# A change to a kernel

A Trainium2 kernel in Tile. Each change is traced through the code before it is run; then its result is given, and at the end why.

## The reference

~~~python
import math
import jax, jax.numpy as jnp
from jax import lax
import numpy as np
D_MODEL = 1024
BATCH = 1
SEQ = 512
DEPTH = 2
DEC_BATCH = 8
DEC_SEQ = 4
PAST_LEN = 4096
PAGE_SIZE = 128
N_RET_HEADS = 4
HD_QK = 128
HD_V = 256
D_RET_QK = N_RET_HEADS * HD_QK
D_RET_V = N_RET_HEADS * HD_V
D_CONV = 1024
CONV_W = 3
D_FF = 2816
CHUNK = 128
ROPE_BASE = 10000.0
NORM_EPS = 1e-6
N_NORMS = 6
IN_SIZES = (D_RET_QK, D_RET_QK, D_RET_V, D_RET_V, D_CONV, D_CONV, D_CONV, 2 * D_MODEL)
N_IN = sum(IN_SIZES)
kernel_name = "retention_shortconv_gated_hybrid_step"
def rmsnorm(x, g):
    xf = x.astype(jnp.float32)
    y = xf * lax.rsqrt(jnp.mean(xf * xf, axis=-1, keepdims=True) + NORM_EPS)
    return (y * g.astype(jnp.float32)).astype(x.dtype)
def head_rmsnorm(x):
    xf = x.astype(jnp.float32)
    return (xf * lax.rsqrt(jnp.mean(xf * xf, axis=-1, keepdims=True) + NORM_EPS)).astype(x.dtype)
def swiglu(x, w_up, w_down):
    gate, up = jnp.split(x @ w_up, 2, axis=-1)
    return (jax.nn.silu(gate) * up) @ w_down
def rotary(x, pos):
    d = x.shape[-1]
    half = d // 2
    inv_freq = ROPE_BASE ** (-(jnp.arange(half, dtype=jnp.float32) * 2.0 / d))
    ang = pos.astype(jnp.float32)[:, None] * inv_freq[None, :]
    cos = jnp.cos(ang)[None, :, None, :]
    sin = jnp.sin(ang)[None, :, None, :]
    xf = x.astype(jnp.float32)
    x1, x2 = xf[..., :half], xf[..., half:]
    return jnp.concatenate([x1 * cos - x2 * sin, x2 * cos + x1 * sin], axis=-1).astype(x.dtype)
def log_gammas():
    gam = 1.0 - jnp.exp(jnp.linspace(math.log(1.0 / 32), math.log(1.0 / 512), N_RET_HEADS, dtype=jnp.float32))
    return jnp.log(gam)
def retention(q, k, v, s0):
    B, T, H, _ = q.shape
    C = math.gcd(T, CHUNK)
    n = T // C
    lg = log_gammas()
    idx = jnp.arange(C, dtype=jnp.float32)
    diff = idx[:, None] - idx[None, :]
    dmat = jnp.where(diff[None] >= 0, jnp.exp(jnp.maximum(diff, 0.0)[None] * lg[:, None, None]), 0.0)
    xi = jnp.exp((idx[:, None] + 1.0) * lg[None, :])[None, :, :, None]
    zeta = jnp.exp((C - 1.0 - idx)[:, None] * lg[None, :])[None, :, :, None]
    g_chunk = jnp.exp(C * lg)[None, :, None, None]
    def to_chunks(t):
        return t.astype(jnp.float32).reshape(B, n, C, H, t.shape[-1]).transpose(1, 0, 2, 3, 4)
    def step(s, blk):
        qc, kc, vc = blk
        scores = jnp.einsum('bihd,bjhd->bhij', qc, kc) * dmat[None]
        inner = jnp.einsum('bhij,bjhe->bihe', scores, vc)
        cross = jnp.einsum('bihd,bhde->bihe', qc, s) * xi
        s_new = g_chunk * s + jnp.einsum('bjhd,bjhe->bhde', kc * zeta, vc)
        return s_new, inner + cross
    s_fin, o = lax.scan(step, s0.astype(jnp.float32), (to_chunks(q), to_chunks(k), to_chunks(v)))
    o = o.transpose(1, 0, 2, 3, 4).reshape(B, T, H, HD_V)
    return o.astype(v.dtype), s_fin.astype(s0.dtype)
def short_conv(a, buf, w):
    T = a.shape[1]
    full = jnp.concatenate([buf.astype(a.dtype), a], axis=1)
    z = sum(w[i] * full[:, i:i + T] for i in range(CONV_W))
    return z, full[:, -(CONV_W - 1):]
def mixer(u, pos, s0, buf0, w_in, conv_w, w_ret_out, w_conv_out, w_o):
    B, T, _ = u.shape
    proj = u @ w_in
    cuts = [int(c) for c in np.cumsum(IN_SIZES)[:-1]]
    q, k, v, g, bg, cg, xc, gates = jnp.split(proj, cuts, axis=-1)
    q = rotary(q.reshape(B, T, N_RET_HEADS, HD_QK), pos)
    k = rotary(k.reshape(B, T, N_RET_HEADS, HD_QK), pos) * (HD_QK ** -0.5)
    v = v.reshape(B, T, N_RET_HEADS, HD_V)
    o, s_new = retention(q, k, v, s0)
    o = head_rmsnorm(o).reshape(B, T, D_RET_V)
    o_ret = (jax.nn.silu(g) * o) @ w_ret_out
    z, buf_new = short_conv(cg * xc, buf0, conv_w)
    o_conv = (bg * z) @ w_conv_out
    gate_r, gate_c = jnp.split(jax.nn.sigmoid(gates), 2, axis=-1)
    merged = gate_r * o_ret + gate_c * o_conv
    return merged @ w_o, s_new, buf_new
def layer(x, pos, s0, buf0, norms, w_ffn1_up, w_ffn1_down, w_in, conv_w, w_ret_out, w_conv_out, w_o,
          w_ffn2_up, w_ffn2_down):
    h = x + 0.5 * rmsnorm(swiglu(rmsnorm(x, norms[0]), w_ffn1_up, w_ffn1_down), norms[1])
    m, s_new, buf_new = mixer(rmsnorm(h, norms[2]), pos, s0, buf0, w_in, conv_w, w_ret_out, w_conv_out, w_o)
    h = h + rmsnorm(m, norms[3])
    h = h + 0.5 * rmsnorm(swiglu(rmsnorm(h, norms[4]), w_ffn2_up, w_ffn2_down), norms[5])
    return h, s_new, buf_new
def setup_inputs(seed: int = 0) -> dict:
    key = jax.random.key(seed)
    ks = jax.random.split(key, 16)
    f32 = jnp.float32
    def nrm(k, shape, scale):
        return jax.random.normal(k, shape, f32) * scale
    return {
        "x_prompt": nrm(ks[0], (BATCH, SEQ, D_MODEL), 1.0),
        "x_sample": nrm(ks[1], (DEC_BATCH, DEC_SEQ, D_MODEL), 1.0),
        "state_ret": nrm(ks[2], (DEPTH, DEC_BATCH, N_RET_HEADS, HD_QK, HD_V), 1.0),
        "state_conv": nrm(ks[3], (DEPTH, DEC_BATCH, CONV_W - 1, D_CONV), 0.5),
        "norms": 1.0 + nrm(ks[4], (DEPTH, N_NORMS, D_MODEL), 0.05),
        "w_ffn1_up": nrm(ks[5], (DEPTH, D_MODEL, 2 * D_FF), D_MODEL ** -0.5),
        "w_ffn1_down": nrm(ks[6], (DEPTH, D_FF, D_MODEL), D_FF ** -0.5),
        "w_in": nrm(ks[7], (DEPTH, D_MODEL, N_IN), D_MODEL ** -0.5),
        "conv_w": nrm(ks[8], (DEPTH, CONV_W, D_CONV), CONV_W ** -0.5),
        "w_ret_out": nrm(ks[9], (DEPTH, D_RET_V, D_MODEL), D_RET_V ** -0.5),
        "w_conv_out": nrm(ks[10], (DEPTH, D_CONV, D_MODEL), D_CONV ** -0.5),
        "w_o": nrm(ks[11], (DEPTH, D_MODEL, D_MODEL), D_MODEL ** -0.5),
        "w_ffn2_up": nrm(ks[12], (DEPTH, D_MODEL, 2 * D_FF), D_MODEL ** -0.5),
        "w_ffn2_down": nrm(ks[13], (DEPTH, D_FF, D_MODEL), D_FF ** -0.5),
    }
def reference(x_prompt, x_sample, state_ret, state_conv, norms, w_ffn1_up, w_ffn1_down, w_in, conv_w,
              w_ret_out, w_conv_out, w_o, w_ffn2_up, w_ffn2_down):
    pos_p = jnp.arange(SEQ, dtype=jnp.int32)
    pos_s = PAST_LEN + jnp.arange(DEC_SEQ, dtype=jnp.int32)
    yp, ys = x_prompt, x_sample
    sp_list, bp_list, ss_list, bs_list = [], [], [], []
    for l in range(DEPTH):
        params = (norms[l], w_ffn1_up[l], w_ffn1_down[l], w_in[l], conv_w[l], w_ret_out[l], w_conv_out[l],
                  w_o[l], w_ffn2_up[l], w_ffn2_down[l])
        s0_p = jnp.zeros((BATCH, N_RET_HEADS, HD_QK, HD_V), x_prompt.dtype)
        b0_p = jnp.zeros((BATCH, CONV_W - 1, D_CONV), x_prompt.dtype)
        yp, sp, bp = layer(yp, pos_p, s0_p, b0_p, *params)
        ys, ss, bs = layer(ys, pos_s, state_ret[l], state_conv[l], *params)
        sp_list.append(sp); bp_list.append(bp); ss_list.append(ss); bs_list.append(bs)
    ret_state_prompt = jnp.stack(sp_list)
    conv_state_prompt = jnp.stack(bp_list)
    ret_state_sample = jnp.stack(ss_list)
    conv_state_sample = jnp.stack(bs_list)
    return (yp, ys, ret_state_prompt, conv_state_prompt, ret_state_sample, conv_state_sample)
_drawn_inputs = setup_inputs
def setup_inputs(seed=0):
    import zlib
    import numpy as np
    out = dict(_drawn_inputs(seed))
    spreads = {}
    factors = {}
    for name, (base, spread) in spreads.items():
        noise = np.random.default_rng([zlib.crc32(name.encode()), seed]).standard_normal(out[name].shape)
        drawn = base * np.exp(spread * noise) if base else spread * noise
        out[name] = __import__('jax').numpy.asarray(drawn.astype(out[name].dtype))
    for name, factor in factors.items():
        out[name] = (out[name] * factor).astype(out[name].dtype)
    return out
~~~

## The kernel

This version passes the check below. Parts that the changes do not touch are left out, as marked.

~~~python
import math
from contextlib import ExitStack
import numpy as np
import concourse.bass as bass
import concourse.tile as tile
from concourse import mybir
F32 = mybir.dt.float32
F32R = mybir.dt.float32r
AF = mybir.ActivationFunctionType
ALU = mybir.AluOpType
DM = 1024
SEQ = 512
DEPTH = 2
NB = 8
TS = 4
NS = NB * TS
NT = SEQ + NS
HALF = NT // 2
# ... lines 19 to 21 left out
DV = 256
DFF = 2816
P = 128
KT = DM // P
FT = DFF // P
PARTS = [(0, 8), (8, 15), (15, 22)]
# ... lines 28 to 42 stand in the diff
    return np.log(gam.astype(np.float64)).astype(np.float32)
def f32exp(x):
    return np.exp(x.astype(np.float32).astype(np.float64)).astype(np.float32)
def constant_table():
    c = np.zeros((P, C_END), np.float32)
    half = DQK // 2
# ... lines 49 to 52 left out
    c[:half, C_COS:C_COS + NT] = cos
    c[half:, C_COS:C_COS + NT] = cos
    c[:half, C_SIN:C_SIN + NT] = sin
    c[half:, C_SIN:C_SIN + NT] = -sin
    lg = log_gammas()
    idx = np.arange(P, dtype=np.float32)
    for h in range(NH):
        c[:, C_XI + h * P:C_XI + (h + 1) * P] = f32exp((idx + 1) * lg[h])[None, :]
        diff = idx[None, :] - idx[:, None]
        c[:, C_DM + h * P:C_DM + (h + 1) * P] = np.where(diff >= 0, f32exp(np.maximum(diff, 0) * lg[h]), 0)
        c[:, C_ZETA + h] = f32exp((P - 1 - idx) * lg[h])
        c[:, C_ZS + h * TS:C_ZS + (h + 1) * TS] = f32exp((TS - 1 - idx[:TS]) * lg[h])[None, :]
        row, col = np.arange(P) % NS, np.arange(NS)
        d = (col[None, :] % TS - row[:, None] % TS).astype(np.float32)
# ... lines 67 to 73 stand in the diff
    for b in range(NB):
        c[:, C_MB + b] = (np.arange(P) % NS) // TS == b
    c[:, C_NEG] = -((np.arange(P) // NS) % 2)
    return c
class Job:
    def __init__(self, w, mv, evac, before=None, after=None):
        self.w, self.mv, self.evac, self.before, self.after = w, mv, evac, before, after
class Trunk:
    def __init__(self, ctx, tc, a):
        self.tc, self.nc, self.a = tc, tc.nc, a
        self.cp = ctx.enter_context(tc.tile_pool(name="const", bufs=1))
        self.up = ctx.enter_context(tc.tile_pool(name="act", bufs=U_BUFS))
        self.tp = ctx.enter_context(tc.tile_pool(name="tmp", bufs=T_BUFS))
        self.wp = ctx.enter_context(tc.tile_pool(name="wts", bufs=1))
        self.pp = ctx.enter_context(tc.tile_pool(name="psum", bufs=1, space=bass.MemoryType.PSUM))
        self.uid = 0
        self.jobs = []
        self.n_loaded = self.n_prepped = 0
        self.raw, self.hl = {}, {}
        self.side = []
        self.clock = self.side_at = 0.0
    def name(self, s):
        self.uid += 1
        return f"{s}_{self.uid}"
    def u(self, s, dt=F32, shape=None):
        return self.up.tile(shape or [P, NT], dt, tag="u", name=self.name(s))
# ... lines 100 to 108 stand in the diff
        return slice(half * HALF, (half + 1) * HALF)
    def load(self, upto):
        while self.n_loaded < min(upto, len(self.jobs)):
            w = self.jobs[self.n_loaded].w
            n = w.shape[1]
            r = self.wp.tile([P, 1024], F32, tag="raw", bufs=RAW_BUFS, name=self.name("raw"))
# ... lines 115 to 121 stand in the diff
            r, n = self.raw.pop(i)
# ... lines 123 to 129 stand in the diff
    def mm(self, ps, w, x, start, stop):
        self.nc.tensor.matmul(out=ps[:, :HALF], lhsT=w, rhs=x, start=start, stop=stop)
    def step(self, i, k, nk, mv, banks):
        hi, lo = self.hl[i]
        ks = slice(k * P, (k + 1) * P)
        xh, xl = mv
        for half, ps in banks:
            self.mm(ps, hi[:, ks], xh[:, self.hs(half)], k == 0, False)
            self.mm(ps, hi[:, ks], xl[:, self.hs(half)], False, False)
        for half, ps in banks:
            self.mm(ps, lo[:, ks], xh[:, self.hs(half)], False, k == nk - 1)
        self.clock += 3 * len(banks) * 0.1157
    def run(self, i):
        j = self.jobs[i]
        self.prep(i + 1 + LOOK)
        if j.before:
            j.before()
        mv = j.mv()
        banks = [(0, self.ps()), (1, self.ps())]
        for k, m in enumerate(mv):
# ... lines 150 to 163 stand in the diff
            return
# ... lines 165 to 180 stand in the diff
        nc.scalar.activation(out=q, in_=y, func=AF.Square)
        nc.vector.scalar_tensor_tensor(out=q, in0=ps[:, :HALF], scalar=-0.5 / d, in1=q, op0=ALU.mult, op1=ALU.mult)
        nc.vector.scalar_tensor_tensor(out=out[:, self.hs(half)], in0=q, scalar=1.5, in1=y, op0=ALU.add, op1=ALU.mult)
    def split(self, hi, lo, x, sl):
        self.nc.scalar.activation(out=hi[:, sl], in_=x[:, sl], func=AF.Copy)
# ... lines 186 to 196 stand in the diff
        up, down = a["w_up"], a["w_down"]
        jobs = []
        ph["y"] = {}
        for pi, (p0, p1) in enumerate(PARTS):
            hh = {}
            def pair(i, hh=hh):
                st = {}
                def mv():
                    return list(zip(ph["xh"], ph["xl"]))
# ... lines 206 to 222 stand in the diff
            def dn(m, pi=pi, p0=p0, p1=p1, hh=hh):
                last = pi == len(PARTS) - 1
                def mv():
                    return [hh[i] for i in range(p0, p1)]
                def ev(half, ps):
                    s = self.hs(half)
                    if pi == 0:
                        if half == 0:
                            ph["y"][m] = self.u("y")
                        nc.scalar.activation(out=ph["y"][m][:, s], in_=ps[:, :HALF], func=AF.Copy)
                    else:
                        y = ph["y"][m][:, s]
                        nc.vector.tensor_tensor(out=y, in0=ps[:, :HALF], in1=y, op=ALU.add)
                        if last:
                            self.y_stats(ph, m, half)
                return Job(down[l, n, m, :, p0 * P:p1 * P], mv, ev)
            jobs += [dn(m) for m in range(KT)]
        return jobs
# ... lines 241 to 247 stand in the diff
        w = a["w_in"]
        jobs = []
        ret, rhl, bz, bzhl, rm, mhl = {}, {}, {}, {}, {}, {}
        ph["y"] = {}
        ph["ret"] = ret
        def mv():
            return list(zip(ph["xh"], ph["xl"]))
        def rot(half, ps, dst, s):
            sl = self.hs(half)
            t = self.t("rot")
            d = dst[:, sl]
            cr, sr = ph["cosr"], ph["sinr"]
            nc.vector.scalar_tensor_tensor(out=d, in0=ps[:, :HALF], scalar=s, in1=cr[:, sl], op0=ALU.mult, op1=ALU.mult)
            for o, i in ((slice(64, 128), slice(0, 64)), (slice(0, 64), slice(64, 128))):
                nc.vector.scalar_tensor_tensor(out=t[o, :], in0=ps[i, :HALF], scalar=s, in1=sr[i, sl],
                                               op0=ALU.mult, op1=ALU.mult)
            nc.vector.tensor_tensor(out=d, in0=d, in1=t, op=ALU.add)
        def head(h):
            st = {"h": h, "v": {}, "sg": {}}
            def ev_q(half, ps):
                if half == 0:
                    st["q"] = self.u("q")
                rot(half, ps, st["q"], 1.0)
            def ev_k(half, ps):
                if half == 0:
                    st["k"] = self.u("k")
                rot(half, ps, st["k"], QK_SCALE)
            def ev_v(e):
                def ev(half, ps):
                    if half == 0:
                        st["v"][e] = self.u("v")
# ... lines 279 to 296 left out
        def conv(f):
            st = {}
            def ev_cg(half, ps):
                t = st[half] = self.t("cg")
                nc.vector.tensor_tensor(out=t, in0=ps[:, :HALF], in1=ph["r2"][:, self.hs(half)], op=ALU.mult)
            def ev_xc(half, ps):
                if half == 0:
                    A = st["A"] = self.u("A")
                    S = st["S"] = self.tp.tile([P, NB, 6], F32, tag="as", bufs=2, name=self.name("as"))
                    nc.gpsimd.memset(A[:, 0:2], 0.0)
                    nc.gpsimd.tensor_copy(S[:, :, 0:2], ph["sc"][:, f])
                A, S = st["A"], st["S"]
# ... lines 309 to 312 left out
                if half == 1:
# ... lines 314 to 317 left out
                    cw = [self.cw[:, (l * 3 + i) * KT + f:(l * 3 + i) * KT + f + 1] for i in range(3)]
# ... lines 319 to 327 left out
            def ev_bg(half, ps):
                s = self.hs(half)
                t = self.t("bg")
                nc.vector.tensor_tensor(out=t, in0=ps[:, :HALF], in1=ph["r"][:, s], op=ALU.mult)
                nc.vector.tensor_tensor(out=st["z"][:, s], in0=st["z"][:, s], in1=t, op=ALU.mult)
                if half == 1:
                    bz[f] = st["z"]
                    if f >= 3:
                        split_bz(f)
            return [Job(w[l, I_CG + f], mv, ev_cg), Job(w[l, I_XC + f], mv, ev_xc), Job(w[l, I_BG + f], mv, ev_bg)]
        def split_bz(f):
            bzhl[f] = (self.u("bh", F32R), self.u("bl", F32R))
            self.split(*bzhl[f], bz.pop(f), slice(0, NT))
        def split_ret(f):
            rhl[f] = (self.u("rh", F32R), self.u("rl", F32R))
            self.split(*rhl[f], ret.pop(f), slice(0, NT))
        def out_pair(m, wi, wo, hl, last):
            st = {}
            def ev_gate(half, ps):
                if half == 0:
                    st["g"] = self.u("gate")
                s = self.hs(half)
                g = st["g"][:, s]
                nc.vector.tensor_tensor(out=g, in0=ps[:, :HALF], in1=ph["r"][:, s], op=ALU.mult)
                nc.scalar.activation(out=g, in_=g, func=AF.Sigmoid)
            def ev_out(half, ps):
                s = self.hs(half)
                g = st["g"][:, s]
                nc.vector.tensor_tensor(out=g, in0=ps[:, :HALF], in1=g, op=ALU.mult)
# ... lines 357 to 367 stand in the diff
                split_ret(f)
# ... lines 369 to 374 stand in the diff
                    ph["y"][m] = self.u("y")
                nc.scalar.activation(out=ph["y"][m][:, self.hs(half)], in_=ps[:, :HALF], func=AF.Copy)
                self.y_stats(ph, m, half)
            return Job(a["w_o"][l, m], lambda: [mhl[f] for f in range(KT)], ev)
        def out_states():
# ... lines 380 to 387 stand in the diff
        jobs[first].before = ready_ret
        first = len(jobs)
        for f in range(3, KT):
            jobs += conv(f)
        jobs[first].before = ready_conv
# ... lines 393 to 403 stand in the diff
    def mix_tables(self, ph, half):
        nc, s = self.nc, self.hs(half)
# ... lines 406 to 412 stand in the diff
        q, k, v, sg = st["q"], st["k"], st["v"], st["sg"]
        ident = self.c(C_ID, P)
        gam4 = float(self.g_sample[h])
        gamc = float(self.g_chunk[h])
        S = slice(SEQ, NT)
# ... lines 418 to 420 left out
        def every_b(at):
            return self.c(at, TS).unsqueeze(1).to_broadcast([P, NB, TS])
        kz, qx = self.tp.tile([P, NS], F32, tag="s", bufs=4, name=self.name("kz")), None
        nc.vector.tensor_tensor(out=bj(kz), in0=bj(k[:, S]), in1=every_b(C_ZS + h * TS), op=ALU.mult)
# ... lines 425 to 428 left out
        nc.vector.tensor_tensor(out=k4[:, :, 1], in0=kb, in1=k4[:, :, 0].bitcast(F32), op=ALU.subtract)
        for e in range(2):
# ... lines 431 to 433 left out
            nc.vector.tensor_tensor(out=v4[:, 1], in0=vb, in1=v4[:, 0].bitcast(F32), op=ALU.subtract)
        kr = self.u("kr")
        nc.vector.tensor_copy(kr[:, 0:128].rearrange("p (i t) -> p i t", i=4), k[:, S].unsqueeze(1).to_broadcast([P, 4, NS]))
        qx = self.tp.tile([P, NS], F32, tag="s", bufs=4, name=self.name("qx"))
        nc.vector.tensor_tensor(out=bj(qx), in0=bj(q[:, S]), in1=every_b(C_XI + h * P), op=ALU.mult)
        qm = self.qm.rearrange("p (b c) -> p b c", c=P + TS)
        nc.vector.tensor_copy(qm[:, :, 0:TS], bj(qx))
        nc.vector.tensor_tensor(out=qm[:, :, NS:NS + TS], in0=bj(qx), in1=qm[:, :, 0:TS].bitcast(F32), op=ALU.subtract)
# ... lines 442 to 444 left out
        def split_state(g):
            hi, lo = d["hl", g] = self.u("s0h", F32R, [P, 2, DV]), self.u("s0l", F32R, [P, 2, DV])
# ... lines 447 to 450 left out
        def s_transposes():
# ... lines 452 to 464 left out
        def s_scores():
# ... lines 466 to 476 left out
        def s_group(g):
            px, py = self.misc(), self.misc()
            hi, lo = d.pop(("hl", g))
            n = 0
            for b in range(2):
                lhsT = self.qm[:, (2 * g + b) * P:(2 * g + b + 1) * P]
                for x in (hi, lo):
                    nc.tensor.matmul(out=px[:, :DV], lhsT=lhsT, rhs=x[:, b], start=n == 0, stop=n == 3 and g != 0)
                    n += 1
            if g == 0:
                nc.tensor.matmul(out=px[:, :DV], lhsT=self.l1, rhs=d["v4"][:, :DV], start=False, stop=True)
            for b in range(2):
                nc.tensor.matmul(out=py[:, b * DV:(b + 1) * DV], lhsT=d["kb", g // 2][:, (2 * g + b) % 4],
                                 rhs=d["v4"][:, :DV], start=True, stop=True)
            self.clock += 0.7
            oc = d["oc"][:64, :DV]
            if g == 0:
                nc.scalar.activation(out=oc, in_=px[:64, :DV], func=AF.Copy)
            else:
                nc.vector.tensor_tensor(out=oc, in0=px[:64, :DV], in1=oc, op=ALU.add)
            s0 = d.pop(("s0", g))
            flat = s0.rearrange("p b e -> p (b e)")
            nc.vector.scalar_tensor_tensor(out=flat, in0=flat, scalar=gam4, in1=py, op0=ALU.mult, op1=ALU.add)
            nc.gpsimd.dma_start(out=a["ret_s"][l, 2 * g:2 * g + 2, h].rearrange("b d e -> d b e"), in_=s0)
            if g + 2 < 4:
                load_state(g + 2)
            if g + 1 < 4:
                split_state(g + 1)
            if g == 1:
                k_masks(1)
        def p_tk():
# ... lines 508 to 513 left out
        def p_tv(i):
            ps = self.misc()
            for c in range(2):
                for e in range(2):
                    at = (2 * i + c) * P
                    nc.tensor.transpose(ps[:, (2 * c + e) * P:(2 * c + e + 1) * P], v[e][:, at:at + P], ident)
            self.clock += 0.44
            d["vn", i] = self.u("vn")
            nc.scalar.activation(out=d["vn", i][:, :SEQ], in_=ps, func=AF.Copy)
        def p_scores():
# ... lines 524 to 536 left out
        def vn(c, e0, e1):
            at = (c % 2) * DV
# ... lines 539 to 541 left out
        def p_states(i):
            ps = self.misc()
            for c in (2 * i, 2 * i + 1):
                nc.tensor.matmul(out=ps[:, (c % 2) * DV:(c % 2 + 1) * DV], lhsT=d["kn"][:, c * P:(c + 1) * P],
                                 rhs=vn(c, 0, DV), start=True, stop=True)
            self.clock += 0.87
            d["S", i] = self.u("S")
            for c in (2 * i, 2 * i + 1):
                u = ps[:, (c % 2) * DV:(c % 2 + 1) * DV]
                if c == 0:
                    nc.vector.tensor_copy(state(1), u)
                else:
                    nc.vector.scalar_tensor_tensor(out=state(c + 1), in0=state(c), scalar=gamc, in1=u,
                                                   op0=ALU.mult, op1=ALU.add)
            if i == 1:
                nc.gpsimd.dma_start(out=a["ret_p"][l, h], in_=state(4))
        def p_out(e):
            ps = self.misc()
            for c in range(4):
                cs = slice(c * P, (c + 1) * P)
                nc.tensor.matmul(out=ps[:, cs], lhsT=vn(c, e * P, (e + 1) * P), rhs=d["sc"][:, cs],
                                 start=True, stop=c == 0)
                if c:
                    nc.tensor.matmul(out=ps[:, cs], lhsT=state(c)[:, e * P:(e + 1) * P], rhs=d["qx"][:, cs],
                                     start=False, stop=True)
            self.clock += 1.52
            d["o", e] = self.u("o")
            nc.scalar.activation(out=d["o", e][:, :SEQ], in_=ps, func=AF.Copy)
        def s_out():
            ps = self.misc()
            for e in range(2):
                nc.tensor.matmul(out=ps[:, e * P:(e + 1) * P], lhsT=d["oc"][:64, e * P:(e + 1) * P],
                                 rhs=self.c(C_SEL, P, 64), start=True, stop=True)
            self.clock += 0.44
            d["acc"] = self.u("hacc")
            q1 = self.u("hsq")
            for e in range(2):
                nc.scalar.activation(out=d["o", e][:, S], in_=ps[:, e * P:e * P + NS], func=AF.Copy)
            nc.scalar.activation(out=d["acc"], in_=d["o", 0], func=AF.Square)
            nc.scalar.activation(out=q1, in_=d["o", 1], func=AF.Square)
            nc.vector.scalar_tensor_tensor(out=d["acc"], in0=q1, scalar=EPS * DV / P, in1=d["acc"],
                                           op0=ALU.add, op1=ALU.add)
            for e in range(2):
                nc.gpsimd.tensor_tensor(out=sg[e], in0=d["o", e], in1=sg[e], op=ALU.mult)
        def h_norm():
            rh = self.u("rh")
            for half in range(2):
                self.rstd(d["acc"], half, rh, DV)
            for e in range(2):
                nc.vector.tensor_tensor(out=sg[e], in0=sg[e], in1=rh, op=ALU.mult)
# ... lines 592 to 681 stand in the diff
        self.g_chunk = f32exp(np.float32(P) * lg)
        self.g_sample = f32exp(np.float32(TS) * lg)
        self.const = self.cp.tile([P, C_END], F32, tag="ct", name="ct")
        self.par = self.cp.tile([P, DEPTH * 6 * KT], F32, tag="par", name="par")
        self.cw = self.cp.tile([P, DEPTH * 3 * KT], F32, tag="cw", name="cw")
# ... lines 687 to 707 stand in the diff
        for ph in phases:
# ... lines 709 to 731 stand in the diff
    w = w.reshape(*b, k // P, P, m // P, P)
    n = len(b)
    return np.ascontiguousarray(w.transpose(*range(n), n + 2, n + 1, n, n + 3)).reshape(*b, m // P, P, k)
def kernel(**inputs):
    import concourse.bacc as bacc
    from concourse.bass_utils import run_bass_kernel_spmd
    i = {n: np.asarray(v) for n, v in inputs.items()}
    x = np.concatenate([i["x_prompt"].reshape(SEQ, DM), i["x_sample"].reshape(NS, DM)], 0)
    arrays = {
        "x": np.ascontiguousarray(x.T).reshape(KT, P, NT),
        "state_ret": np.ascontiguousarray(i["state_ret"]),
        "state_conv": np.ascontiguousarray(
            i["state_conv"].reshape(DEPTH, NB, 2, KT, P).transpose(0, 4, 3, 1, 2)),
        "norms": np.ascontiguousarray(i["norms"].reshape(DEPTH * 6 * KT, P).T),
        "conv_w": np.ascontiguousarray(i["conv_w"].reshape(DEPTH * 3 * KT, P).T),
        "consts": constant_table(),
# ... lines 748 to 754 left out
    outs = {
        "y": (KT, P, NT),
        "ret_p": (DEPTH, NH, DQK, DV),
        "ret_s": (DEPTH, NB, NH, DQK, DV),
        "conv_out": (DEPTH, P, KT, 18),
# ... lines 760 to 777 left out
~~~

## The check

Each version is built for the chip and then run in the instruction-level simulator with its race detector on. The run must end, and the outputs must be finite and agree with the reference within bounds. A version can fail by a data race, a semaphore race, a deadlock, NaN or inf, wrong values, a read of memory that it has not written, or a refusal by the build. The simulator fills memory that was never written with NaN and refuses most reads of bytes that still belong to an earlier tile. Tile gives a tile its slot at its first write; tiles of one tag take their slots in the order in which the code first writes them, while other ready work may be reordered; a deadlock over slots is found when the kernel is built.

## Change 1, to the kernel above

~~~diff
--- before.py
+++ after.py
@@ -28,15 +28,16 @@
 EPS = 1e-6
 QK_SCALE = DQK ** -0.5
 C_COS, C_SIN, C_XI, C_DM = 0, 544, 1088, 1600
-C_ID, C_ONE, C_SEL = 2112, 2240, 2368
-C_ZETA, C_ZS, C_MS, C_MB, C_NEG = 2496, 2500, 2516, 2644, 2652
-C_END = 2656
+C_ID, C_SEL = 2112, 2240
+C_ZETA, C_ZS, C_MS, C_MB, C_NEG = 2368, 2372, 2388, 2516, 2524
+C_END = 2528
 I_Q, I_K, I_V, I_G, I_BG, I_CG, I_XC, I_GR, I_GC = 0, 4, 8, 16, 24, 32, 40, 48, 56
 RAW_BUFS = 3
 HL_BUFS = 6
 LOOK = 4
-U_BUFS = 57
-T_BUFS = 8
+U_BUFS = 47
+T_BUFS = 12
+TAIL = 5
 def log_gammas():
     lin = np.linspace(math.log(1.0 / 32), math.log(1.0 / 512), NH, dtype=np.float32)
     gam = np.float32(1.0) - np.exp(lin.astype(np.float64)).astype(np.float32)
@@ -67,7 +68,6 @@
         same = (col[None, :] // TS == row[:, None] // TS) & (d >= 0)
         c[:, C_MS + h * NS:C_MS + (h + 1) * NS] = np.where(same, f32exp(np.maximum(d, 0) * lg[h]), 0)
     c[:, C_ID:C_ID + P] = np.eye(P)
-    c[:, C_ONE:C_ONE + P] = 1
     for i in range(NS):
         c[i, C_SEL + i] = 1
         c[NS + i, C_SEL + i] = 1
@@ -100,9 +100,9 @@
     def t(self, s, dt=F32):
         return self.tp.tile([P, HALF], dt, tag="t", name=self.name(s))
     def ps(self):
-        return self.pp.tile([P, 512], F32, tag="mm", bufs=6, name=self.name("mm"))
+        return self.pp.tile([P, 512], F32, tag="mm", bufs=4, name=self.name("mm"))
     def misc(self):
-        return self.pp.tile([P, 512], F32, tag="misc", bufs=2, name=self.name("misc"))
+        return self.pp.tile([P, 512], F32, tag="misc", bufs=4, name=self.name("misc"))
     def c(self, at, n, rows=P):
         return self.const[:rows, at:at + n]
     def hs(self, half):
@@ -115,7 +115,7 @@
             self.nc.sync.dma_start(out=r[:, :n], in_=w)
             self.raw[self.n_loaded] = (r, n)
             self.n_loaded += 1
-    def prep(self, upto):
+    def prep(self, upto, eng=None):
         while self.n_prepped < min(upto, len(self.jobs)):
             i = self.n_prepped
             self.load(i + 1)
@@ -123,7 +123,7 @@
             hi = self.wp.tile([P, 1024], F32R, tag="whi", bufs=HL_BUFS, name=self.name("whi"))
             lo = self.wp.tile([P, 1024], F32R, tag="wlo", bufs=HL_BUFS, name=self.name("wlo"))
             self.nc.scalar.activation(out=hi[:, :n], in_=r[:, :n], func=AF.Copy)
-            self.nc.vector.tensor_tensor(out=lo[:, :n], in0=r[:, :n], in1=hi[:, :n].bitcast(F32), op=ALU.subtract)
+            (eng or self.nc.vector).tensor_tensor(out=lo[:, :n], in0=r[:, :n], in1=hi[:, :n].bitcast(F32), op=ALU.subtract)
             self.hl[i] = (hi, lo)
             self.n_prepped += 1
             self.load(i + 1 + RAW_BUFS)
@@ -150,14 +150,17 @@
             self.step(i, k, len(mv), m, banks)
             self.tick()
         for half, ps in banks:
-            j.evac(half, ps)
+            self.evac(j, half, ps)
         if j.after:
             j.after()
+    def evac(self, j, half, ps):
+        rest = j.evac(half, ps)
+        if rest:
+            rest()
     def tick(self, drain=False):
         while self.side and (drain or self.clock - self.side_at >= self.side[0][0]):
             self.side.pop(0)[1]()
-            self.side_at = self.clock
-    def square_sum(self, acc, half, src, f, pool=True):
+    def square_sum(self, acc, half, src, f, later=None):
         nc = self.nc
         if f == 0:
             nc.scalar.activation(out=acc[:, self.hs(half)], in_=src, func=AF.Square)
@@ -165,16 +168,19 @@
         q = self.t("sq")
         nc.scalar.activation(out=q, in_=src, func=AF.Square)
         a = acc[:, self.hs(half)]
-        if f == KT - 1:
+        if f < KT - 1:
+            nc.gpsimd.tensor_tensor(out=a, in0=a, in1=q, op=ALU.add)
+            return
+        def last():
             nc.vector.scalar_tensor_tensor(out=a, in0=q, scalar=EPS * DM / P, in1=a, op0=ALU.add, op1=ALU.add)
-        elif pool:
-            nc.gpsimd.tensor_tensor(out=a, in0=a, in1=q, op=ALU.add)
+        if later is None:
+            last()
         else:
-            nc.vector.tensor_tensor(out=a, in0=a, in1=q, op=ALU.add)
+            later.append(last)
     def rstd(self, acc, half, out, d):
         nc = self.nc
         ps = self.misc()
-        nc.tensor.matmul(out=ps[:, :HALF], lhsT=self.c(C_ONE, P), rhs=acc[:, self.hs(half)], start=True, stop=True)
+        nc.tensor.matmul(out=ps[:, :HALF], lhsT=self.ones, rhs=acc[:, self.hs(half)], start=True, stop=True)
         self.clock += 0.457
         y, q = self.t("y0"), self.t("yq")
         nc.scalar.activation(out=y, in_=ps[:, :HALF], func=AF.Abs_reciprocal_sqrt, scale=1.0 / d)
@@ -186,11 +192,6 @@
         self.nc.vector.tensor_tensor(out=lo[:, sl], in0=x[:, sl], in1=hi[:, sl].bitcast(F32), op=ALU.subtract)
     def gain(self, l, n, f):
         return self.par[:, (l * 6 + n) * KT + f:(l * 6 + n) * KT + f + 1]
-    def scaled_split(self, hi, lo, f, half, g):
-        nc, s = self.nc, self.hs(half)
-        nc.scalar.activation(out=hi[:, s], in_=self.x[f][:, s], func=AF.Copy, scale=g)
-        nc.vector.scalar_tensor_tensor(out=lo[:, s], in0=self.x[f][:, s], scalar=g, in1=hi[:, s].bitcast(F32),
-                                       op0=ALU.mult, op1=ALU.subtract)
     def ffn_jobs(self, ph):
         nc, a = self.nc, self.a
         l, n = ph["l"], ph["n"]
@@ -206,17 +207,19 @@
                 def ev_gate(half, ps):
                     g = st[half] = self.t("sg")
                     nc.vector.tensor_tensor(out=g, in0=ps[:, :HALF], in1=ph["r"][:, self.hs(half)], op=ALU.mult)
-                    nc.scalar.activation(out=g, in_=g, func=AF.Silu)
+                    return lambda: nc.scalar.activation(out=g, in_=g, func=AF.Silu)
                 def ev_up(half, ps):
                     if half == 0:
                         hh[i] = (self.u("hh", F32R), self.u("hl", F32R))
                     s = self.hs(half)
                     t = self.t("tu")
                     nc.vector.tensor_tensor(out=t, in0=ps[:, :HALF], in1=ph["r"][:, s], op=ALU.mult)
-                    nc.vector.tensor_tensor(out=t, in0=t, in1=st[half], op=ALU.mult)
                     hi, lo = hh[i]
-                    nc.scalar.activation(out=hi[:, s], in_=t, func=AF.Copy)
-                    nc.vector.tensor_tensor(out=lo[:, s], in0=t, in1=hi[:, s].bitcast(F32), op=ALU.subtract)
+                    def rest():
+                        nc.vector.tensor_tensor(out=t, in0=t, in1=st[half], op=ALU.mult)
+                        nc.scalar.activation(out=hi[:, s], in_=t, func=AF.Copy)
+                        nc.vector.tensor_tensor(out=lo[:, s], in0=t, in1=hi[:, s].bitcast(F32), op=ALU.subtract)
+                    return rest
                 return [Job(up[l, n, i], mv, ev_gate), Job(up[l, n, FT + i], mv, ev_up)]
             for i in range(p0, p1):
                 jobs += pair(i)
@@ -241,7 +244,8 @@
     def y_stats(self, ph, m, half):
         if m == 0 and half == 0:
             ph["yacc"] = self.u("yacc")
-        self.square_sum(ph["yacc"], half, ph["y"][m][:, self.hs(half)], m)
+        later = ph.setdefault("last", []) if half else None
+        self.square_sum(ph["yacc"], half, ph["y"][m][:, self.hs(half)], m, later)
     def mix_jobs(self, ph):
         nc, a = self.nc, self.a
         l = ph["l"]
@@ -357,11 +361,17 @@
                 if not last:
                     rm[m] = st["g"]
                     return
-                if half == 0:
+                if half == 0 and (m < 3 or m == KT - 1):
                     mhl[m] = (self.u("mh", F32R), self.u("ml", F32R))
                 nc.vector.tensor_tensor(out=g, in0=rm[m][:, s], in1=g, op=ALU.add)
-                self.split(*mhl[m], st["g"], s)
+                if m in mhl:
+                    self.split(*mhl[m], st["g"], s)
+                else:
+                    rm[m] = st["g"]
             return [Job(w[l, wi + m], mv, ev_gate), Job(wo[l, m], lambda: [hl[f] for f in range(KT)], ev_out)]
+        def square_r():
+            ph["r2"] = self.u("r2")
+            nc.gpsimd.tensor_tensor(out=ph["r2"], in0=ph["r"], in1=ph["r"], op=ALU.mult)
         def ready_ret():
             self.tick(drain=True)
             for f in range(KT):
@@ -369,6 +379,10 @@
         def ready_conv():
             for f in range(3):
                 split_bz(f)
+        def ready_merged():
+            for m in range(3, KT - 1):
+                mhl[m] = (self.u("mh", F32R), self.u("ml", F32R))
+                self.split(*mhl[m], rm.pop(m), slice(0, NT))
         def wo(m):
             def ev(half, ps):
                 if half == 0:
@@ -380,8 +394,10 @@
             nc.gpsimd.dma_start(out=a["conv_out"][l], in_=ph["cs"])
         for h in range(NH):
             jobs += head(h)
+        first = len(jobs)
         for f in range(3):
             jobs += conv(f)
+        jobs[first].before = square_r
         first = len(jobs)
         for m in range(KT):
             jobs += out_pair(m, I_GR, a["w_ret_out"], rhl, False)
@@ -393,11 +409,12 @@
         jobs[-1].after = out_states
         for m in range(KT):
             jobs += out_pair(m, I_GC, a["w_conv_out"], bzhl, True)
+        jobs[-1].before = ready_merged
         jobs += [wo(m) for m in range(KT)]
         return jobs
     def mix_start(self, ph):
         nc, l = self.nc, ph["l"]
-        ph["cosr"], ph["sinr"], ph["r2"] = self.u("cosr"), self.u("sinr"), self.u("r2")
+        ph["cosr"], ph["sinr"] = self.u("cosr"), self.u("sinr")
         ph["sc"] = self.tp.tile([P, KT, NB, 2], F32, tag="sc", bufs=1, name=self.name("sc"))
         ph["cs"] = self.tp.tile([P, KT, 18], F32, tag="cs", bufs=1, name=self.name("cs"))
         nc.gpsimd.dma_start(out=ph["sc"], in_=self.a["state_conv"][l])
@@ -406,7 +423,6 @@
         r = ph["r"][:, s]
         nc.vector.tensor_tensor(out=ph["cosr"][:, s], in0=r, in1=self.c(C_COS, NT)[:, s], op=ALU.mult)
         nc.vector.tensor_tensor(out=ph["sinr"][:, s], in0=r, in1=self.c(C_SIN, NT)[:, s], op=ALU.mult)
-        nc.gpsimd.tensor_tensor(out=ph["r2"][:, s], in0=r, in1=r, op=ALU.mult)
     def retention(self, ph, st):
         nc, a = self.nc, self.a
         h, l = st["h"], ph["l"]
@@ -592,90 +608,167 @@
                 ph["ret"][2 * h + e] = sg[e]
             d.clear()
         self.side_at = self.clock
-        self.side += [(1.5, s_transposes), (1.0, s_scores)]
-        self.side += [(2.0, lambda g=g: s_group(g)) for g in range(4)]
-        self.side += [(1.5, p_tk), (1.0, lambda: p_tv(0)), (1.0, lambda: p_tv(1)), (1.0, p_scores),
-                      (1.0, lambda: p_states(0)), (1.0, lambda: p_states(1)),
-                      (2.0, lambda: p_out(0)), (1.5, lambda: p_out(1)), (1.5, s_out), (4.0, h_norm)]
-    def run_part(self, i, half):
-        j = self.jobs[i]
-        mv = j.mv()
+        self.side += [(1.5, s_transposes), (3.0, p_tk), (4.5, s_scores), (6.0, lambda: p_tv(0)), (7.5, lambda: s_group(0)),
+                      (9.0, lambda: p_tv(1)), (11.5, lambda: s_group(1)), (13.0, p_scores), (15.5, lambda: s_group(2)),
+                      (17.0, lambda: p_states(0)), (19.5, lambda: s_group(3)), (21.0, lambda: p_states(1)),
+                      (24.0, lambda: p_out(0)), (26.5, lambda: p_out(1)), (29.0, s_out), (34.0, h_norm)]
+    def run_part(self, i, half, mid=None, at=0):
+        mv = self.jobs[i].mv()
         ps = self.ps()
         for k, m in enumerate(mv):
             self.step(i, k, len(mv), m, [(half, ps)])
+            if mid and k == at:
+                mid()
         return ps
-    def post_chain(self, ph, nxt, f, half):
-        nc, s = self.nc, self.hs(half)
-        t = self.t("yg")
-        nc.vector.scalar_tensor_tensor(out=t, in0=ph["y"][f][:, s], scalar=self.gpost(ph, f), in1=ph["ry"][:, s],
-                                       op0=ALU.mult, op1=ALU.mult)
-        nc.vector.tensor_tensor(out=self.x[f][:, s], in0=self.x[f][:, s], in1=t, op=ALU.add)
-        if nxt is None:
-            nc.sync.dma_start(out=self.a["y"][f, :, s], in_=self.x[f][:, s])
-        else:
-            self.pre_chain(nxt, f, half)
-    def pre_chain(self, nxt, f, half):
-        if half == 0:
-            if f == 0:
-                nxt["xh"], nxt["xl"] = [], []
-                nxt["acc"], nxt["r"] = self.u("acc"), self.u("r")
-            nxt["xh"].append(self.u("xh", F32R))
-            nxt["xl"].append(self.u("xl", F32R))
-        self.scaled_split(nxt["xh"][f], nxt["xl"][f], f, half, self.gain(nxt["l"], nxt["pre"], f))
-        self.square_sum(nxt["acc"], half, self.x[f][:, self.hs(half)], f)
     def gpost(self, ph, f):
         at = (ph["l"] * 3 + ph["pre"] // 2) * KT + f
         return self.gp[:, at:at + 1]
-    def head_jobs(self, nxt, i0, half, mid=None):
-        banks = [self.ps() for _ in range(3)]
+    def pre_tiles(self, nxt):
+        nxt["acc"], nxt["r"] = self.u("acc"), self.u("r")
+        nxt["xh"] = [self.u("xh", F32R) for _ in range(KT)]
+        nxt["xl"] = [self.u("xl", F32R) for _ in range(KT)]
+    def pre_hi(self, nxt, f, half):
+        s = self.hs(half)
+        self.nc.scalar.activation(out=nxt["xh"][f][:, s], in_=self.x[:, f, s], func=AF.Copy,
+                                  scale=self.gain(nxt["l"], nxt["pre"], f))
+    def pre_lo(self, nxt, f, half):
+        s = self.hs(half)
+        self.nc.vector.scalar_tensor_tensor(
+            out=nxt["xl"][f][:, s], in0=self.x[:, f, s], scalar=self.gain(nxt["l"], nxt["pre"], f),
+            in1=nxt["xh"][f][:, s].bitcast(F32), op0=ALU.mult, op1=ALU.subtract)
+    def pre_sum(self, nxt, f, half):
+        self.square_sum(nxt["acc"], half, self.x[:, f, self.hs(half)], f)
+    def chain(self, ph, nxt, half):
+        nc, s = self.nc, self.hs(half)
+        ts = {}
+        def scale(f):
+            t = ts[f] = self.t("yg")
+            nc.vector.scalar_tensor_tensor(out=t, in0=ph["y"][f][:, s], scalar=self.gpost(ph, f), in1=ph["ry"][:, s],
+                                           op0=ALU.mult, op1=ALU.mult)
+        def add(f):
+            x = self.x[:, f, s]
+            nc.vector.tensor_tensor(out=x, in0=x, in1=ts.pop(f), op=ALU.add)
+            if nxt is None:
+                nc.sync.dma_start(out=self.a["y"][f, :, s], in_=x)
+            else:
+                self.pre_hi(nxt, f, half)
+        def finish(f):
+            self.pre_lo(nxt, f, half)
+            self.pre_sum(nxt, f, half)
+        plan = [(f, 0, scale, f) for f in range(KT)]
+        plan += [(f + 1, 1, add, f) for f in range(KT)]
+        if nxt is not None:
+            plan += [(f + 2, 2, finish, f) for f in range(KT)]
+        at = 0
+        for t, _, fn, f in sorted(plan, key=lambda p: p[:2]):
+            if int(t) > at:
+                yield int(t)
+                at = int(t)
+            fn(f)
+        yield at + 1
+    def head_jobs(self, nxt, i0, half, hooks):
+        banks = [self.ps() if 3 * half + n < 4 else self.misc() for n in range(3)]
         for k in range(KT):
             for n in range(3):
                 self.step(i0 + n, k, KT, (nxt["xh"][k], nxt["xl"][k]), [(half, banks[n])])
-            if mid and k == 1:
-                mid()
+            if k in hooks:
+                hooks[k]()
         return banks
     def boundary(self, ph, nxt, i):
-        tail = [i, i + 1, i + 2]
-        self.prep(i + 3)
+        pool = self.nc.gpsimd
+        tail = [i + n for n in range(TAIL)]
+        self.prep(i + HL_BUFS)
+        self.nc.scalar.preload_act_table(AF.Abs_reciprocal_sqrt)
+        ph["ry"] = self.u("ry")
         for n in tail:
-            self.jobs[n].evac(0, self.run_part(n, 0))
-        self.prep(i + 5)
-        self.jobs[tail[0]].evac(1, self.run_part(tail[0], 1))
-        ph["ry"] = self.u("ry")
-        self.rstd(ph["yacc"], 0, ph["ry"], DM)
-        ps1 = self.run_part(tail[1], 1)
-        ps2 = self.run_part(tail[2], 1)
-        for f in range(KT):
-            self.post_chain(ph, nxt, f, 0)
-            if f == 2:
-                self.jobs[tail[1]].evac(1, ps1)
-            if f == 4:
-                self.jobs[tail[2]].evac(1, ps2)
+            self.evac(self.jobs[n], 0, self.run_part(n, 0))
+        parts = [self.run_part(tail[0], 1, lambda: self.rstd(ph["yacc"], 0, ph["ry"], DM), 5)]
+        parts += [self.run_part(n, 1) for n in tail[1:]]
+        self.evac(self.jobs[tail[0]], 1, parts[0])
+        if nxt is not None:
+            self.pre_tiles(nxt)
+        for step in self.chain(ph, nxt, 0):
+            if step % 2 == 0 and 0 < step // 2 < TAIL:
+                self.evac(self.jobs[tail[step // 2]], 1, parts[step // 2])
+                self.prep(min(i + HL_BUFS + step // 2, i + TAIL + 3))
+        def mid():
+            ph["last"].pop()()
+            self.rstd(ph["yacc"], 1, ph["ry"], DM)
+            for step in self.chain(ph, nxt, 1):
+                if step == 3 and nxt is not None:
+                    self.prep(i + TAIL + 4, pool)
         if nxt is None:
-            self.rstd(ph["yacc"], 1, ph["ry"], DM)
-            for f in range(KT):
-                self.post_chain(ph, nxt, f, 1)
-            return
-        self.prep(i + 6)
-        def mid():
-            self.rstd(ph["yacc"], 1, ph["ry"], DM)
-            for f in range(KT):
-                self.post_chain(ph, nxt, f, 1)
-        self.enter(nxt, i + 3, mid)
-    def enter(self, nxt, i0, mid):
+            mid()
+        else:
+            self.enter(nxt, i + TAIL, {3: mid})
+    def enter(self, nxt, i0, hooks):
+        nc = self.nc
         if nxt["kind"] == "mix":
             self.mix_start(nxt)
-        banks = [self.head_jobs(nxt, i0, 0, mid)]
-        self.rstd(nxt["acc"], 0, nxt["r"], DM)
-        def tables():
-            self.rstd(nxt["acc"], 1, nxt["r"], DM)
-        banks.append(self.head_jobs(nxt, i0, 1))
-        tables()
+        def free(banks):
+            ts = []
+            for ps in banks:
+                t = self.t("out")
+                nc.scalar.activation(out=t, in_=ps[:, :HALF], func=AF.Copy)
+                ts.append(t)
+            return ts
+        outs = [free(self.head_jobs(nxt, i0, 0, hooks))]
+        self.prep(i0 + 5, nc.gpsimd)
+        outs.append(free(self.head_jobs(nxt, i0, 1, {1: lambda: self.rstd(nxt["acc"], 0, nxt["r"], DM)})))
+        self.prep(i0 + 6)
+        self.rstd(nxt["acc"], 1, nxt["r"], DM)
+        self.prep(i0 + 7)
         for half in range(2):
             if nxt["kind"] == "mix":
                 self.mix_tables(nxt, half)
             for n in range(3):
-                self.jobs[i0 + n].evac(half, banks[half][n])
+                self.evac(self.jobs[i0 + n], half, outs[half][n])
+    def begin(self, ph):
+        nc, a = self.nc, self.a
+        nc.sync.dma_start(out=self.par, in_=a["norms"])
+        xin = a["x"].rearrange("f p t -> p f t")
+        raw = [self.wp.tile([P, 1024], F32, tag="raw", bufs=RAW_BUFS, name=self.name("raw")) for _ in range(3)]
+        hl = self.hl
+        for n in range(3):
+            hl[n] = (self.wp.tile([P, 1024], F32R, tag="whi", bufs=HL_BUFS, name=self.name("whi")),
+                     self.wp.tile([P, 1024], F32R, tag="wlo", bufs=HL_BUFS, name=self.name("wlo")))
+        self.pre_tiles(ph)
+        A, B = self.hs(0), self.hs(1)
+        for g in range(2):
+            fs, ks = slice(4 * g, 4 * g + 4), slice(512 * g, 512 * g + 512)
+            nc.sync.dma_start(out=self.x[:, fs, A], in_=xin[:, fs, A])
+            for n in range(3):
+                nc.sync.dma_start(out=raw[n][:, ks], in_=self.jobs[n].w[:, ks])
+        for g in range(2):
+            fs = slice(4 * g, 4 * g + 4)
+            nc.sync.dma_start(out=self.x[:, fs, B], in_=xin[:, fs, B])
+        self.n_loaded = self.n_prepped = 3
+        for g in range(2):
+            ks = slice(512 * g, 512 * g + 512)
+            for n in range(4):
+                self.pre_hi(ph, 4 * g + n, 0)
+                self.pre_lo(ph, 4 * g + n, 0)
+                if n < 3:
+                    hi, lo = hl[n]
+                    nc.scalar.activation(out=hi[:, ks], in_=raw[n][:, ks], func=AF.Copy)
+                    nc.vector.tensor_tensor(out=lo[:, ks], in0=raw[n][:, ks], in1=hi[:, ks].bitcast(F32), op=ALU.subtract)
+        self.load(6)
+        for f in range(KT):
+            self.pre_sum(ph, f, 0)
+        for f in range(KT):
+            self.pre_hi(ph, f, 1)
+            self.pre_lo(ph, f, 1)
+        self.prep(4)
+        for f in range(KT):
+            self.pre_sum(ph, f, 1)
+        self.enter(ph, 0, {})
+        nc.sync.dma_start(out=self.const, in_=a["consts"])
+        nc.sync.dma_start(out=self.cw, in_=a["conv_w"])
+        for l in range(DEPTH):
+            for n, s in ((0, 0.5), (1, 1.0), (2, 0.5)):
+                src = self.par[:, (l * 6 + 2 * n + 1) * KT:(l * 6 + 2 * n + 2) * KT]
+                nc.vector.tensor_scalar(out=self.gp[:, (l * 3 + n) * KT:(l * 3 + n + 1) * KT], in0=src, scalar1=s,
+                                        scalar2=None, op0=ALU.mult)
     def trunk(self):
         nc, a = self.nc, self.a
         lg = log_gammas()
@@ -687,21 +780,11 @@
         self.gp = self.cp.tile([P, DEPTH * 3 * KT], F32, tag="gp", name="gp")
         self.qm = self.cp.tile([P, NB * (P + TS)], F32R, tag="qm", name="qm")
         self.l1 = self.cp.tile([P, P], F32R, tag="l1", name="l1")
-        nc.scalar.dma_start(out=self.par, in_=a["norms"])
-        self.x = []
-        for f in range(KT):
-            x = self.u("x")
-            nc.scalar.dma_start(out=x, in_=a["x"][f])
-            self.x.append(x)
-        nc.scalar.dma_start(out=self.const, in_=a["consts"])
-        nc.scalar.dma_start(out=self.cw, in_=a["conv_w"])
+        self.x = self.cp.tile([P, KT, NT], F32, tag="x", name="x")
+        self.ones = self.cp.tile([P, P], F32, tag="ones", name="ones")
+        nc.gpsimd.memset(self.ones, 1.0)
         nc.gpsimd.memset(self.qm.bitcast(F32), 0.0)
         nc.gpsimd.memset(self.l1.bitcast(F32), 0.0)
-        for l in range(DEPTH):
-            for n, s in ((0, 0.5), (1, 1.0), (2, 0.5)):
-                src = self.par[:, (l * 6 + 2 * n + 1) * KT:(l * 6 + 2 * n + 2) * KT]
-                nc.vector.tensor_scalar(out=self.gp[:, (l * 3 + n) * KT:(l * 3 + n + 1) * KT], in0=src, scalar1=s,
-                                        scalar2=None, op0=ALU.mult)
         phases, starts = [], []
         for l in range(DEPTH):
             phases += [dict(kind="ffn", l=l, n=0, pre=0), dict(kind="mix", l=l, pre=2), dict(kind="ffn", l=l, n=1, pre=4)]
@@ -709,23 +792,16 @@
             starts.append(len(self.jobs))
             self.jobs += self.mix_jobs(ph) if ph["kind"] == "mix" else self.ffn_jobs(ph)
         starts.append(len(self.jobs))
-        self.load(RAW_BUFS)
-        first = phases[0]
-        for half in range(2):
-            for f in range(KT):
-                self.pre_chain(first, f, half)
-            if half == 0:
-                self.prep(3)
-        self.enter(first, 0, None)
+        self.begin(phases[0])
         for n, ph in enumerate(phases):
             i1 = starts[n + 1]
-            for i in range(starts[n] + 3, i1 - 3):
+            for i in range(starts[n] + 3, i1 - TAIL):
                 self.run(i)
-            self.boundary(ph, phases[n + 1] if n + 1 < len(phases) else None, i1 - 3)
+            self.boundary(ph, phases[n + 1] if n + 1 < len(phases) else None, i1 - TAIL)
 def build(nc, dram):
     with tile.TileContext(nc) as tc, ExitStack() as ctx:
         t = Trunk(ctx, tc, dram)
-        with tc.manual_schedule():
+        with tc.manual_schedule(engines={mybir.EngineType.PE, mybir.EngineType.SP}):
             t.trunk()
 def tiles_of(w):
     *b, k, m = w.shape
~~~

### Trace

**Step 1. The hunks in order.**
- Constants: `C_ONE` goes, later offsets drop by 128, `C_END` 2528. `U_BUFS` 57 to 47, `T_BUFS` 8 to 12, `TAIL = 5`.
- `constant_table`: the ones block goes.
- PSUM tags: `mm` 6 to 4 buffers, `misc` 2 to 4.
- `prep` takes an engine for the `lo` subtraction.
- `run` calls `self.evac`, which runs a returned closure. `tick` no longer moves `side_at`.
- `square_sum` may put its last add in a list. `rstd` uses `self.ones`.
- FFN evacuations return their second part. `y_stats` defers for half 1.
- `ev_out` allocates `mhl` only for m < 3 and m = 7, and otherwise stores back in `rm`. `square_r` and `ready_merged` are new.
- Side work gets cumulative times and a mixed order.
- `boundary`, `chain`, `enter` and `begin` are rewritten. `self.x` is one const tile. Only PE and SP are scheduled manually.

**Step 2. Constants and space.** `C_SEL` 2240 + 128 = 2368, `C_ZETA` + 4 = 2372, `C_ZS` + 16 = 2388, `C_MS` + 128 = 2516, `C_MB` + 8 = 2524, `C_NEG` + 4 = 2528. No blocks overlap.
SBUF per partition: x adds 8·544·4 = 17408 and ones adds 512. const loses 512, and ten u tiles lose 21760. Four t tiles add 4·1088 = 4352. The sum is 0, so the total is unchanged. PSUM is 4 + 4 = 8 banks of 2 KiB, which is all of it.

**Step 3. Who writes the moved data in `begin`?** `self.ones` is filled by `nc.gpsimd.memset(self.ones, 1.0)` before the first `rstd`. `par` is loaded first, before `gain` is read. x half A arrives in two DMAs of four f, and half B likewise; each is written before `pre_hi` reads it. The raw weights of jobs 0 to 2 arrive in two 512-column halves and are split by the same halves. `const`, `cw` and `gp` are written after `enter`, but the first phase is FFN: its entry uses only `ones`, `acc` and `r`. The first `gpost` read is in `boundary`, later. All of these reads are covered.

**Step 4. Weight slots (`HL_BUFS` 6).** At the boundary `prep(i + 6)` holds jobs i to i+5. At step 2 job i+6 needs job i's slot, whose last matmul was in `parts[0]`, earlier on PE. Job i+7 takes i+1's. `prep(i + TAIL + 4)` brings job i+8 into i+2's. In `enter`, i0+4 = i+9 takes i+3's, i+10 takes i+4's, and i+11 takes that of i0, whose two halves are finished. There is no cycle here.

**Step 5. Can five `parts` fit in four `mm` banks?** `parts` opens half-1 banks for five jobs before `self.evac(self.jobs[tail[0]], 1, parts[0])` is written. The fifth matmul group needs the bank of `parts[0]`. Its reader is a Vector add (FFN) or a ScalarE copy (wo), which needs only `parts[0]` and a y tile that half 0 allocated. Those engines are not in the manual set, so this work can go ahead while PE waits. The head's three `ps()` wait on `parts[1]` onward, whose evacuations likewise do not need later PE work. The head's second half takes one `mm` and two `misc`, and `rstd` takes one more `misc`.

**Step 6. Do all deferred pieces run?** `chain` yields 1 to 10, or 1 to 9 with `nxt` None. Steps 2, 4, 6 and 8 evacuate tails 1 to 4, so m = 7 half 1 appends `last` at step 8, and `ph["last"].pop()()` comes later in `mid`. Half 0's last add is immediate, before the `rstd` at k = 5 of `parts[0]`. FFN part 2 has 7 k steps, so k = 5 exists. In `chain`, `scale(f)`, `add(f)` and `finish(f)` fall at f, f+1 and f+2, so the hi split precedes lo.

**Step 7. t tiles.** `free` holds six copies, `rstd` two, and the FFN evacuation a few more (`sg`, `tu`), with earlier copies dying as they go. Twelve is enough.

**Step 8. Side order.** `s_scores` (4.5) precedes `s_group(0)` (7.5), the two `p_tv` and `p_tk` precede `p_scores` and `p_states`, and all four groups precede `s_out`. The bodies of `s_scores` and `p_tk` are left out in part. `ready_ret` drains the list before `ret` is split.

**Step 9. u tiles in the second out_pair loop.** xh/xl 16, r 1, bzhl 16 and rm 8 make 41. For m = 0, 1, 2 the peaks are 44, 45 and 46. For m = 3 to 6 no `mhl` is taken and the level is 45 at most. `ready_merged` runs before the last job, when xh/xl are dead after the final gate. The count stays under 47; keeping the merged value in `g` is what makes it fit.

**Step 10. Is that stored value right for both halves?** `run` calls the evacuation for half 0 and then for half 1. Take m = 3, with `rm[3]` = R, the gated retention tile from the first loop, and `st["g"]` = G.
- Half 0: `g` = G[0:272] becomes ps·g. `mhl` is not allocated, since 3 is neither below 3 nor 7. `in0=rm[m][:, s]` is R[0:272], so G[0:272] = R + G, which is right. Then, as `m in mhl` is false, `rm[m] = st["g"]`, so `rm[3]` is now G.
- Half 1: `g` = G[272:544] becomes ps·g. `in0=rm[m][:, s]` is now G[272:544] itself, and so is `in1`. The result is twice gate_c·o_conv. R[272:544] is never read.

Could the rebinding be kept from half 1? It sits in the else branch with no test on `half`, so it happens at half 0. The same occurs for m = 4, 5 and 6. For m = 0, 1, 2 and 7 `m in mhl` is true, `rm[m]` stays R, and both halves are right.

**Step 11. Effect.** `ready_merged` splits `rm.pop(m)` over all NT columns. Channels 384 to 895 of merged, for tokens 272 to 511 and all 32 sample tokens, hold 2·gate_c·o_conv instead of gate_r·o_ret + gate_c·o_conv. They feed `w_o`, then a norm, then the addition to h. Half the channels being wrong gives an error of the size of the signal itself, in y and in the layer-1 states. Everything is finite and written: the in-place add is one Vector instruction with equal operands, so no race, NaN or unwritten read comes from it.

**Step 12. Remaining places.** `square_r` runs before conv(0), after r's two halves are written; `ev_cg` then reads r2. `preload_act_table` is a builder call whose rules the Trainium skill does not give. The GpSimd `lo` subtraction reads and writes only SBUF, which is legal.

**Step 13. Weighing.** The certain fault is `rm[m] = st["g"]` at half 0, which is met on every schedule. Less certain are u-slot pressure in the interleaved retention, where some lines are hidden, and the builder call. The forecast is a build and run that complete with finite but wrong outputs.

Verdict before the run: it gives wrong values (chance of passing: 3 in 100).

### Result

The version gave wrong values.

~~~text
output 0 (1, 512, 1024): relative error 3.522e-01 (under 2e-2 is asked for); farthest at (0, 287, 179): 1.521876573562622 for -3.5527095794677734
output 1 (8, 4, 1024): relative error 5.281e-01 (under 2e-2 is asked for); farthest at (1, 1, 831): 4.822164535522461 for 0.38336676359176636
output 2 (2, 1, 4, 128, 256): relative error 2.946e-01 (under 2e-2 is asked for); farthest at (1, 0, 3, 60, 94): -0.051943838596343994 for 2.555995464324951
output 3 (2, 1, 2, 1024): relative error 3.025e-01 (under 2e-2 is asked for); farthest at (1, 0, 0, 755): 2.102476119995117 for -0.3926388621330261
output 4 (2, 8, 4, 128, 256): relative error 6.663e-02 (under 2e-2 is asked for); farthest at (1, 2, 3, 83, 83): -0.06633192300796509 for -0.7175065875053406
output 5 (2, 8, 2, 1024): relative error 3.478e-01 (under 2e-2 is asked for); farthest at (1, 4, 0, 834): 0.515882134437561 for -3.197181224822998
~~~

## Trying a fix

Step 10 found this fault: `rm[m] = st["g"]` runs at half 0 for m = 3 to 6. The farthest error of output 0, token 287, lies in half 1 (272 to 543), and output 1 holds only half-1 tokens. One repair is to rebind only after half 1 has read the retention tile.

~~~diff
--- before.py
+++ after.py
@@ -367,5 +367,5 @@
                 if m in mhl:
                     self.split(*mhl[m], st["g"], s)
-                else:
+                elif half == 1:
                     rm[m] = st["g"]
             return [Job(w[l, wi + m], mv, ev_gate), Job(wo[l, m], lambda: [hl[f] for f in range(KT)], ev_out)]
~~~

Half 0 now leaves `rm[m]` on the retention tile, so both halves add it, and `ready_merged` later splits the full merged tile. The old tile's last read moves from half 0 to half 1 of the same job, before the next job writes its gate tile, so the peak of 46 out of 47 stays. A slot deadlock is unlikely since the failing build already passed; a second value fault hidden by the first is the remaining risk. Chance of passing: 90 in 100.

The patched version passed the check.

The run confirms that `elif half == 1:` cures the fault: both halves now read the retention tile, and the sum is still stored back for `ready_merged`. The patched version was not run on a chip. The patch adds no order and gives up no part of the change. Storing the sum in a dict of its own, which `ready_merged` then reads, would do as well. The passing run does not prove the forecast's peak of 46 tiles.

## Why change 1 failed

The rule comes from the code: a Python name rebound while the instructions are written changes what later instructions read. The kernel before the change never rebound `rm[m]` in this loop; it split `st["g"]` at once for every m. The wrong operand is in the program itself, so a chip would compute the same wrong sum (not run).

The trace in hindsight. The trace's forecast was right, and by the true cause. Step 10 decided it, by following one m through both halves; step 11's channels and tokens recount correctly.

Step 3 is false where it says the first phase's "entry uses only `ones`, `acc` and `r`": `head_jobs` also reads `nxt["xh"]`, `nxt["xl"]` and the split weights. None of these is `const`, `cw` or `gp`, so its conclusion stands.

Step 7's "Twelve is enough" gives no full count. Step 8 rests partly on left-out bodies, and step 12 leaves `preload_act_table` open. The patched version passed with all of these unchanged, so the simulator and build accept them; that settles nothing about a chip.

To carry over. When a change stores a result back under the name of its own input inside a callback that runs more than once, such as once per half, trace each later call with the new binding and check that it still reads the tile it is meant to read.
